# A change to a kernel

A Trainium2 kernel in raw Bass. Each change is traced through the code before it is run; then its result is given, and at the end why.

## The inputs

From the reference program:

~~~python
D_MODEL = 1024
BATCH = 1
SEQ = 256
DEPTH = 2
DEC_BATCH = 8
DEC_SEQ = 8
PAST_LEN = 2048
PAGE_SIZE = 128
PLE_DIM = 256
W_POOL = 512
POOL_WINDOWS = (2, 4, 8, 16)
N_POOL_GROUPS = 4
POOL_GROUP = W_POOL // N_POOL_GROUPS
POOL_BUF = max(POOL_WINDOWS) - 1
W_SCONV = 512
SCONV_K = 3
W_CCONV = 512
CCONV_K = 31
D_FF = 2816
N_BRANCH = 3
IN_COLS = W_POOL + 3 * W_SCONV + 2 * W_CCONV + N_BRANCH * D_MODEL
EPS = 1e-6
kernel_name = "hybrid_pool_shortconv_conformer_decoder_step"
~~~

The reference program's inputs, by name, type and shape:

~~~text
x_prompt: float32 [1, 256, 1024]
x_sample: float32 [8, 8, 1024]
p_prompt: float32 [2, 1, 256, 256]
p_sample: float32 [2, 8, 8, 256]
state_pool: float32 [2, 8, 15, 512]
state_sconv: float32 [2, 8, 2, 512]
state_cconv: float32 [2, 8, 30, 512]
g_f1_pre: float32 [2, 1024]
w_f1_gate: float32 [2, 1024, 2816]
w_f1_up: float32 [2, 1024, 2816]
w_f1_down: float32 [2, 2816, 1024]
g_f1_post: float32 [2, 1024]
g_mix_pre: float32 [2, 1024]
w_in: float32 [2, 1024, 6144]
pool_w: float32 [2, 4, 128, 128]
pool_scale: float32 [2, 512]
w_pool_out: float32 [2, 512, 1024]
sc_conv: float32 [2, 3, 512]
w_sc_out: float32 [2, 512, 1024]
cf_conv: float32 [2, 31, 512]
cf_conv_b: float32 [2, 512]
cf_ln_g: float32 [2, 512]
cf_ln_b: float32 [2, 512]
w_cf_out: float32 [2, 512, 1024]
w_o: float32 [2, 1024, 1024]
g_mix_post: float32 [2, 1024]
g_f2_pre: float32 [2, 1024]
w_f2_gate: float32 [2, 1024, 2816]
w_f2_up: float32 [2, 1024, 2816]
w_f2_down: float32 [2, 2816, 1024]
g_f2_post: float32 [2, 1024]
g_ple_pre: float32 [2, 1024]
w_ple_gate: float32 [2, 1024, 1024]
w_ple_proj: float32 [2, 256, 1024]
g_ple_post: float32 [2, 1024]
g_final: float32 [1024]
~~~

## The kernel

This version passes the check below. Parts that the changes do not touch are left out, as marked.

~~~python
from contextlib import ExitStack
import concourse.bass as bass
from concourse import mybir
F32 = mybir.dt.float32
F32R = mybir.dt.float32r
ALU = mybir.AluOpType
ACT = mybir.ActivationFunctionType
P = 128
DEPTH = 2
D = 1024
DFF = 2816
W = 512
PLE = 256
SEQ, NSEQ, SLEN = 256, 8, 8
T = SEQ + NSEQ * SLEN
TPAD = 384
DT, FT, WT, PT = D // P, DFF // P, W // P, PLE // P
EPS = 1e-6
CK, SK, WMAX = 31, 3, 16
CH, SH, AH = CK - 1, SK - 1, WMAX - 1
# ... lines 21 to 33 left out
HMAX = max(HALF.values())
# ... lines 35 to 58 left out
_COLS = [("g_f1_post", DT), ("g_mix_pre", DT), ("g_mix_post", DT), ("g_f2_pre", DT), ("g_f2_post", DT),
         ("g_ple_pre", DT), ("g_ple_post", DT), ("g_next", DT), ("pool_scale", WT), ("cf_conv_b", WT),
         ("cf_ln_g", WT), ("cf_ln_b", WT), ("sc_conv", SK * WT), ("cf_conv", CK * WT)]
COL = {n: sum(k for _, k in _COLS[:i]) for i, (n, _) in enumerate(_COLS)}
NCOL = sum(k for _, k in _COLS)
FIRST_G = DEPTH * NCOL
# ... lines 65 to 70 left out
def trunk(nc, x, par, side, early, w_proj, g_rows, streams, y, states):
    with ExitStack() as ctx:
        def sb(name, cols, dt=F32, where=ctx):
            return where.enter_context(nc.sbuf_tensor(name, [P, *cols], dt))
        def sem(name):
            return ctx.enter_context(nc.semaphore(name))
        raw = sb("raw", [4, HMAX])
        w_hi_sb = sb("w_hi_sb", [4, HMAX], F32R)
        w_lo_sb = sb("w_lo_sb", [4, HMAX], F32R)
        h = sb("h", [DT, T])
        x_hi = sb("x_hi", [DT, T], F32R)
        x_lo = sb("x_lo", [DT, T], F32R)
        f = sb("f", [DT, T])
        ga = sb("ga", [2, T])
        gb = sb("gb", [2, T])
        sg = sb("sg", [RING3, T])
        sq = sb("sq", [2, T])
        ssq = sb("ssq", [TPAD])
        rb = sb("rb", [T])
        pars = sb("pars", [NPAR])
        cur = sb("cur", [NCOL])
# ... lines 92 to 117 left out
        gate = sb("gate", [DT, T])
        ps = ctx.enter_context(nc.psum_tensor("ps", [P, 8, 512], F32))
        STATB = 7
        bc = ps[:, STATB, 64:64 + T]
        FIRST_BANKS = (4, 5, 6, 3)
# ... lines 123 to 136 left out
        SHORT_SUM = ps[:, 6, 0:T]
# ... lines 138 to 150 left out
        moved = sem("moved")
        squared = sem("squared")
        f_out = sem("f_out")
# ... lines 154 to 157 left out
        bc_full = sem("bc_full")
        rb_ready = sem("rb_ready")
        par_ready = sem("par_ready")
        step_t = sem("step_t")
        h_ready = sem("h_ready")
        xhi_ready = sem("xhi_ready")
        x0_hi = sem("x0_hi")
# ... lines 165 to 170 left out
        proj_hi_ready = sem("proj_hi_ready")
        proj_split = sem("proj_split")
        proj_done = sem("proj_done")
        proj_dve = sem("proj_dve")
# ... lines 175 to 180 stand in the diff
        swi = sem("swi")
        mid_ready = sem("mid_ready")
        glu_ready = sem("glu_ready")
        cv_ready = sem("cv_ready")
# ... lines 185 to 235 left out
        def v_f(L, n, m):
            return (L * 3 + n) * DT + m + 3
        def v_stat(L, name):
            return L * NSTAT + (1 if name is None else STAT[name] + 2)
        def v_bc(L, name):
            return L * len(SPREAD) + SPREAD.index(name) + 1
# ... lines 242 to 262 left out
        STEP = [ga[:, 0, :], ga[:, 1, :], gb[:, 0, :], gb[:, 1, :]]
        CHASE_SQ = [bg[:, i, :] for i in range(WT)] + [cc[:, i, :] for i in range(WT)]
# ... lines 265 to 281 left out
                return tail[:, m, :, :].rearrange("p a t -> p (a t)")
            return t[:, 4 * c + m, b * P:(b + 1) * P]
        POOL_X = (2, 4, 6)
        win_flat = win[:, :, :].rearrange("p k w -> p (k w)")
# ... lines 286 to 291 stand in the diff
            def load_x(c):
                k = slice(2 * c, 2 * c + 2)
                sp.dma_start(h[:, k, :], x.rearrange("p (k t) -> p k t", t=T)[:, k, :]).then_inc(x_in[c], 16)
            def load_first(half, cols, signal):
                n = HALF["f1_up"]
                src = streams["f1_up"][half // 2, :, :].rearrange("p (h n) -> p h n", h=2)
                sp.dma_start(raw[:, half, cols], src[:, half % 2, cols]).then_inc(signal, 16)
            def load_pair(L, ph, pair):
                src = streams[ph]
                for s in range(2):
                    sp.wait_ge(w_lo, L * NHALF + 4 * (PAIR0[ph] + pair) + 2 * s + 2)
                    row = (L * PAIRS[ph] + pair) * 2 + s
                    sp.dma_start(raw[:, 2 * s:2 * s + 2, 0:HALF[ph]],
                                 src[bass.ds(row, 1), :, :].rearrange("a p (h n) -> (a p) h n", h=2)
# ... lines 306 to 320 left out
            for L in range(DEPTH):
# ... lines 322 to 325 left out
                for ph, n, _ in PHASES:
# ... lines 327 to 330 left out
                    if ph == "wo":
                        sp.wait_ge(moved, v_moved(L, "out1", DT - 1))
# ... lines 333 to 351 left out
        def _(pe):
            WARM_SIG, WARM_ROOT, WARM_X = 6, 3, 9
            WARM_FIRST, WARM_SECOND = 12, 2
            def products(out, w, n, rhs_hi, rhs_lo, start, stop):
                whi, wlo = w_hi_sb[:, w, n:n + P], w_lo_sb[:, w, n:n + P]
                pe.matmul(out, whi, rhs_hi, start=start, stop=False, skip_group_check=True)
                pe.matmul(out, whi, rhs_lo, start=False, stop=False, skip_group_check=True)
                return pe.matmul(out, wlo, rhs_hi, start=False, stop=stop, skip_group_check=True)
            def wait_half(L, ph, pair, j):
                pe.wait_ge(w_lo, v_half(L, ph, pair, j) + 4)
            def pair_of_x(L, ph, pair, moved0, between={}, stat=None, banks_free=False, xl=None, inside={}):
                for j in range(4):
# ... lines 364 to 366 left out
                    else:
                        pe.wait_ge(moved, moved0 + j - 4)
                    for k in range(DT):
                        if xl is not None and j == 0:
                            pe.wait_ge(x_ready, xl + k + 1)
                        if (j, k) in inside:
                            inside[j, k](L, stat)
                        mm = products(ps[:, j, 0:T], j, k * P, x_hi[:, k, :], x_lo[:, k, :], k == 0, k == DT - 1)
# ... lines 375 to 377 left out
            def first_pair(L, ph, xl, new_hi):
                def wait_hi(k):
                    n, at, b = new_hi
                    if k == 0:
# ... lines 382 to 399 stand in the diff
                        pe.wait_ge(x_lo_pool, v_pool_x(new_hi[1], new_hi[0], k))
                    else:
# ... lines 402 to 408 stand in the diff
                    pe.wait_ge(proj_act, (L + 1) * PROJ_ACT)
                for k in range(DT):
                    if ph == "pg" and k == 5 and L == LAST:
                        turn_h(0)
# ... lines 413 to 418 stand in the diff
            def turn_h(i):
                if CHUNKS[i][1] is None:
                    pe.wait_ge(tails, 1)
                for m in range(4):
                    mm = pe.transpose(ps[:, HT_BANK[i], m * P:(m + 1) * P], tokens_of(h, H_TAIL, m, i), ident[:, :])
                mm.then_inc(turned, 1)
            def turn_rest_of_h(L, _):
                pe.wait_ge(moved, v_moved(L, "pg", 2))
# ... lines 427 to 432 left out
            def keep_warm(n, cols=T):
                for _ in range(n):
                    pe.matmul(ps[:, FIRST_BANKS[2], 0:cols], pw_hi[:, 0:P], p_hi[:, 0:cols], start=True, stop=True)
            def sums(L, name):
# ... lines 437 to 442 left out
                if tailed:
                    if name == "post4":
                        keep_warm(WARM_ROOT)
                    pe.wait_ge(squared, v_sq(L, name, n - 1))
# ... lines 447 to 451 left out
            def wide_sums(L, name):
                pe.wait_ge(summed, v_sq(L, name, (WT if name == "ln" else DT) - 1))
                pe.matmul(bc, ones[:, :], ssq[:, 0:T], start=True, stop=True).then_inc(stat_full, 1)
            def spread(L, name):
# ... lines 456 to 459 left out
                mm.then_inc(bc_full, 1)
# ... lines 461 to 522 left out
            def last_post4():
# ... lines 524 to 529 left out
                pe.wait_ge(moved, v_moved(L, "pg", 5))
# ... lines 531 to 538 left out
                pe.wait_ge(squared, v_sq(L, "post4", DT - 1))
# ... lines 540 to 546 left out
            def last_sums():
                pe.wait_ge(root_ready, v_stat(LAST, "post4"))
                pe.wait_ge(fold_ready, 2)
                pe.wait_ge(moved, v_moved(LAST, "pg", DT - 1))
                for i, (b, c) in enumerate(CHUNKS):
# ... lines 552 to 555 left out
                    mm = pe.matmul(ps[:, STATB, b:b + 1], (fold if c is None else ident)[:, :], acc[:, i:i + 1],
                                   start=i == 0, stop=i >= 2, skip_group_check=True)
                mm.then_inc(stat_full, 1)
            pe.wait_ge(moved, 4)
            warm(WARM_FIRST)
            pe.wait_ge(const_ready, 6)
            for L in range(DEPTH):
                if L == 0:
                    very_first_pair()
                else:
                    first_pair(L, "f1_up", L * NX, (3, L - 1, "b4"))
                pair_of_x(L, "f1_up", 1, v_moved(L, "f1_up", 4), banks_free=True,
                          inside={(0, 5): wide_sums} if L else {(0, 2): wide_sums})
                with pe.Fori(2, PAIRS["f1_up"]) as i:
# ... lines 570 to 579 stand in the diff
                        pair_of_x(L, ph, i, v_moved(L, ph, 4 * i))
                pe.wait_ge(yb_ready, L * WT + WT)
                narrow(L, "out0", WT, y0_hi, y0_lo)
                pair_of_x(L, "gate1", 0, v_moved(L, "gate1", 0))
                def pool_products(L, _):
                    pe.wait_ge(pw_split, L * 2 + 4)
                    for g in range(WT):
                        pe.wait_ge(pm_ready, L * WT + g + 1)
                        if g == 3:
                            pe.wait_ge(moved, v_moved(L, "gate1", 4))
# ... lines 590 to 595 left out
                pe.wait_ge(moved, v_moved(L, "poolw", WT - 1))
                narrow(L, "out1", WT, y0_hi, y0_lo)
                pe.wait_ge(ln_sum, L * (WT - 1) + WT - 1)
                pe.matmul(bc, meanw[:, :], pmf[:, :], start=True, stop=True).then_inc(ln_mean, 1)
# ... lines 600 to 604 left out
                for j in range(2):
                    wait_half(L, "wo", 0, j)
                    pe.wait_ge(moved, v_moved(L, "out2", 8) + j - 4)
                    for k in range(DT - 2):
                        if j == 0:
                            pe.wait_ge(x_ready, v_x(L, "m", k))
                        products(ps[:, j, 0:T], j, k * P, x_hi[:, k, :], x_lo[:, k, :], k == 0, False)
                pe.wait_ge(x_ready, v_x(L, "m", DT - 1))
# ... lines 613 to 616 left out
                for j in (2, 3):
                    wait_half(L, "wo", 0, j)
                    pe.wait_ge(moved, v_moved(L, "out2", 8) + j - 4)
# ... lines 620 to 662 left out
        def _(act):
            def split(L, ph, pair, j):
# ... lines 665 to 668 left out
                act.activation(w_hi_sb[:, j, 0:n], raw[:, j, 0:n], ACT.Copy).then_inc(w_hi, 1)
            def square(src, L, name, m, par):
                act.wait_ge(summed, v_sq(L, name, m - 2))
                act.activation(sq[:, par, :], src, ACT.Square).then_inc(squared, 1)
            def finish_root(L, name):
                act.wait_ge(stat_full, v_stat(L, name))
                twice = 4.0 if name in ("post1", "post3") else 1.0
                width = W if name == "ln" else D
                e = eps[:, 1:2] if twice == 4.0 else eps[:, 0:1]
                act.activation(root[:, :], ps[:, STATB, 0:3], ACT.Sqrt, bias=e, scale=twice / width).then_inc(root_ready, 1)
            def wide_root(L, name):
                act.wait_ge(stat_full, v_stat(L, name))
                e, scale = (eps[:, 1:2], 4.0 / D) if name == "post3" else (eps[:, 0:1], 1.0 / (W if name == "ln" else D))
                act.activation((pmf if name == "ln" else rb)[:, :], bc, ACT.Sqrt, bias=e, scale=scale).then_inc(root_ready, 1)
            def keep_rb(L, name):
                act.wait_ge(bc_full, v_bc(L, name))
                act.activation(rb[:, :], bc, ACT.Copy).then_inc(rb_ready, 1)
            def output(src, L, name, m, par, gain):
                square(src, L, name, m, par)
                act.activation(f[:, bass.ds(m, 1), :] if not isinstance(m, int) else f[:, m, :], src, ACT.Copy,
                               scale=cur[:, bass.ds(COL[gain] + m, 1)] if not isinstance(m, int)
                               else cur[:, COL[gain] + m:COL[gain] + m + 1]).then_inc(f_out, 1)
            def last_output(src, L, name, m, par, gain, nxt):
                square(src, L, name, m, par)
                act.activation(f[:, m, :], src, ACT.Copy, scale=cur[:, COL[gain] + m:COL[gain] + m + 1]).then_inc(f_out, 1)
                finish_root(L, name)
                split(*nxt, 3)
# ... lines 696 to 701 stand in the diff
                        keep_product(L, q)
# ... lines 703 to 721 stand in the diff
                act.activation(HT[i], ps[:, HT_BANK[i], :], ACT.Copy).then_inc(h_kept, 1)
            def gain(L, q):
                c = COL["g_ple_post"] + q
                act.activation(f[:, q, :], gate[:, q, :], ACT.Copy, scale=cur[:, c:c + 1]).then_inc(gained, 1)
# ... lines 726 to 738 left out
            def sigmoid(out, src, L, ph, n):
                act.wait_ge(moved, v_moved(L, ph, n))
                act.activation(out, src, ACT.Sigmoid).then_inc(sig, 1)
# ... lines 742 to 747 left out
            def down_step(L, ph, nxt, pair, prev_pair, name, gain, last=False):
                for j in range(4):
                    if j >= 2:
                        act.wait_ge(halves_done, v_half(L, ph, prev_pair, j) + 4)
                        if j == 3 and last:
                            last_output(ps[:, 1, 0:T], L, name, DT - 1, 1, gain, (L, nxt, pair))
                            break
                        output(ps[:, j % 2, 0:T], L, name, 2 * prev_pair + j % 2, j % 2, gain)
                    split(L, nxt, pair, j)
            def ffn(L, up, dn, after, name, gain):
                up_step(L, up, up, 1, 0, split_from=4)
                if up == "f1_up":
                    act.wait_ge(early_in, L * 16 + 16)
                    act.activation(p_hi[:, :], p_raw, ACT.Copy).then_inc(pw_hi_ready, 1)
                    act.activation(pw_hi[:, :], pw_raw, ACT.Copy).then_inc(pw_hi_ready, 1)
                with act.Fori(2, PAIRS[up]) as i:
                    up_step(L, up, up, i, i - 1)
                up_step(L, up, dn, 0, PAIRS[up] - 1)
                if up == "f2_up":
                    act.wait_ge(proj_in, L * 16 + 16)
                    act.wait_ge(halves_done, v_half(L, up, PAIRS[up] - 1, 3) + 4)
                    act.activation(proj_hi, proj_raw, ACT.Copy).then_inc(proj_hi_ready, 1)
# ... lines 770 to 775 stand in the diff
                k = next(tap_of_3, None)
                if k is None:
                    return
                if k == 1:
# ... lines 780 to 783 left out
                c = COL["cf_conv"] + k * WT + 3
                for i in range(2):
                    op = act.activation(tok(i, sg[:, k % RING3, :]), part(i, cbuf, CH, 3, k), ACT.Copy, scale=cur[:, c:c + 1])
                op.then_inc(prod3, 1)
            def gates(L, ph, group, name, m0, nxt, pair):
                for j in range(4):
                    split(L, nxt, pair, j)
                    sigmoid(gate[:, m0 + j, :], ga[:, j % 2, :], L, group, j)
                    product3(L)
            def first_x(m):
                act.activation(x_hi[:, m, :], h[:, m, :], ACT.Copy,
                               scale=pars[:, FIRST_G + m:FIRST_G + m + 1]).then_inc(xhi_ready, 1)
            def first_split(j, cols, come, signal):
                act.wait_ge(come, 16)
                act.activation(w_hi_sb[:, j, cols], raw[:, j, cols], ACT.Copy).then_inc(signal, 1)
            def first_square(m):
                if m >= 2:
                    act.wait_ge(summed, m - 1)
                act.activation(sq[:, m % 2, :], h[:, m, :], ACT.Square).then_inc(squared, 1)
# ... lines 803 to 820 left out
            for L in range(DEPTH):
# ... lines 822 to 852 left out
                for j in range(4):
                    split(L, "out1", 0, j)
                    sigmoid(gate[:, 4 + j, :], ga[:, j % 2, :], L, *(("gate1", 4 + j) if j < 2 else ("gate1b", j - 2)))
                    if j == 1:
                        for g in range(WT):
                            act.wait_ge(poolw_done, L * WT + g + 1)
                            act.activation(y0_hi[:, g, :], POOLW_OUT[g], ACT.Copy,
                                           scale=cur[:, COL["pool_scale"] + g:COL["pool_scale"] + g + 1]).then_inc(ya_hi, 1)
# ... lines 861 to 873 left out
                for t in range(WT):
                    act.wait_ge(ln_step, L * 3 * WT + WT + t + 1)
                    act.activation(sg[:, t, :], cc[:, t, :], ACT.Sigmoid,
                                   scale=cur[:, COL["cf_ln_g"] + t:COL["cf_ln_g"] + t + 1],
# ... lines 878 to 942 left out
            for i in range(2):
                act.wait_ge(hg_ready, i + 1)
                b = CHUNKS[i][0]
                act.activation(HG[i], HG[i], ACT.Copy, scale=rinv[:, b:b + 1]).then_inc(y_act, 1)
# ... lines 947 to 951 left out
        def _(dve):
            def split(L, ph, pair, j):
                dve.wait_ge(w_hi, v_half(L, ph, pair, j))
                n = HALF[ph]
                dve.tensor_tensor(w_lo_sb[:, j, 0:n], raw[:, j, 0:n], w_hi_sb[:, j, 0:n].bitcast(F32),
                                  ALU.subtract).then_inc(w_lo, 1)
            def add_square(L, name, m, par, src=None):
                dve.wait_ge(squared, v_sq(L, name, m))
                first = isinstance(m, int) and m == 0
                src = sq[:, par, :] if src is None else src
                ends = name in TAILED and isinstance(m, int) and m == DT - 2
                if first:
                    dve.tensor_copy(ssq[:, 0:T], src).then_inc(summed, 1)
                else:
                    dve.wait_ge(summed, v_sq(L, name, m - 1))
                    dve.tensor_tensor(ssq[:, 0:T], ssq[:, 0:T], src, ALU.add).then_inc(summed, 2 if ends else 1)
# ... lines 968 to 970 left out
            def invert_all(L, name):
                dve.wait_ge(root_ready, v_stat(L, name))
                row = (pmf if name == "ln" else rb)[:, :]
                dve.reciprocal(row, row).then_inc(rinv_ready, 1)
            def keep_product(L, q):
                dve.wait_ge(proj_done, L * DT + q + 1)
                dve.tensor_copy(gate[:, q, :], ps[:, PROJ_BANKS[q], 0:T]).then_inc(early_dve if q < EARLY else proj_dve, 1)
            def ple_h(i):
                c = COL["g_ple_post"] + i
                dve.scalar_tensor_tensor(h[:, i, :], STEP[i % len(STEP)], cur[:, c:c + 1], h[:, i, :], ALU.mult, ALU.add).then_inc(h_ready, 1)
            def boundary(L, n, b, post, pre, gain, nxt):
# ... lines 982 to 1005 stand in the diff
                    keep_product(L, EARLY + 1)
                if n == 3:
                    split(*nxt, 1)
# ... lines 1009 to 1015 left out
                dve.wait_ge(bc_full, v_bc(L, post))
                if n < 3:
                    dve.wait_ge(f_out, v_f(L, n, DT - 2))
                step(0)
                new_h(0)
# ... lines 1021 to 1027 stand in the diff
                for i in range(2, DT):
                    step(i)
                    new_h(i)
                    if i - 1 not in POOL_X:
                        x_low(i - 1)
                x_low(DT - 1)
                split(*nxt, 3)
                for m in range(DT):
                    if m == DT // 2 and n != 2:
                        split(nxt[0], nxt[1], 1, 0)
                    add_square(L, pre, m, None, CHASE_SQ[m])
                if n == 2:
                    split(L, "pg", 1, 0)
# ... lines 1041 to 1050 left out
            def move(out, bank):
                dve.tensor_tensor(out, ps[:, bank, 0:T], rb[:, :], ALU.mult).then_inc(moved, 1)
            def up_step(L, ph, which, nxt, pair, prev_pair, banks, split_from=0):
                for j in range(4):
# ... lines 1055 to 1058 left out
                    move((ga, gb)[j % 2][:, g, :], banks[j])
                    if j >= split_from:
                        split(L, nxt, pair, j)
            def down_step(L, nxt, pair, prev_pair, name, last=False):
                for j in range(4):
                    if j == 2 or j == 3 and not (last and name in TAILED):
                        add_square(L, name, 2 * prev_pair + j % 2, j % 2)
                    if j < 3 or not last:
                        split(L, nxt, pair, j)
            def ffn(L, up, dn, after, which, name):
                up_step(L, up, which, up, 1, 0, FIRST_BANKS, split_from=3)
                if up == "f1_up":
                    dve.wait_ge(pw_hi_ready, L * 2 + 2)
                    dve.tensor_tensor(p_lo[:, :], p_raw, p_hi[:, :].bitcast(F32), ALU.subtract).then_inc(pw_split, 1)
                    dve.tensor_tensor(pw_lo[:, :], pw_raw, pw_hi[:, :].bitcast(F32), ALU.subtract).then_inc(pw_split, 1)
                with dve.Fori(2, PAIRS[up]) as i:
                    up_step(L, up, which, up, i, i - 1, range(4))
                up_step(L, up, which, dn, 0, PAIRS[up] - 1, range(4))
                if up == "f2_up":
                    dve.wait_ge(proj_hi_ready, L + 1)
                    dve.tensor_tensor(proj_lo, proj_raw, proj_hi.bitcast(F32), ALU.subtract).then_inc(proj_split, 1)
# ... lines 1080 to 1085 stand in the diff
                    dve.wait_ge(halves_done, v_half(L, ph, pair, j) + 4)
                    dve.wait_ge(sig, v_sig(L, sname, m0 + j - 2))
                    move(ga[:, j % 2, :], banks[j])
                    split(L, *nxt, j)
# ... lines 1090 to 1094 left out
            def long_taps(L, n):
                for _ in range(n):
                    k, t = next(todo)
                    c = COL["cf_conv"] + k * WT + t
# ... lines 1099 to 1101 left out
                    for i in range(2):
                        src = part(i, cbuf, CH, t, k)
                        before = tok(i, row if t == 3 else LONG_SUM[t])
                        dst = tok(i, row) if k == CK - 1 else before
                        if k == 0:
                            b = COL["cf_conv_b"] + t
                            if t == 2:
                                dve.wait_ge(tap, L * NTAP + 2 * TAP_AT[CK - 1, 0] + i + 1)
                            dve.tensor_scalar(dst, src, cur[:, c:c + 1], cur[:, b:b + 1], ALU.mult, ALU.add).then_inc(tap, 1)
                        else:
                            dve.wait_ge(tap, L * NTAP + 2 * TAP_AT[k - 1, t] + i + 1)
                            dve.scalar_tensor_tensor(dst, src, cur[:, c:c + 1], before, ALU.mult, ALU.add).then_inc(tap, 1)
            NC3 = (2 * SK + 1) * WT
            def short_conv(L, t):
                dve.wait_ge(cv_ready, L * WT + t + 1)
                for k in range(SK):
                    c = COL["sc_conv"] + k * WT + t
                    for i in range(2):
                        src, before = part(i, sbuf, SH, t, k), tok(i, SHORT_SUM)
                        dst = tok(i, f[:, t, :]) if k == SK - 1 else before
                        if k == 0:
                            if t:
                                dve.wait_ge(c3, L * NC3 + 2 * SK * (t - 1) + 2 * (SK - 1) + i + 1)
                            dve.tensor_scalar(dst, src, cur[:, c:c + 1], None, ALU.mult).then_inc(c3, 1)
# ... lines 1126 to 1128 left out
            def short_gate(L, t):
                dve.wait_ge(c3, L * NC3 + 2 * SK * (t + 1))
                dve.wait_ge(moved, v_moved(L, "bgate", t))
                dve.tensor_tensor(f[:, t, :], f[:, t, :], bg[:, t, :], ALU.mult).then_inc(c3, 1)
            dve.memset(ssq[:, T:TPAD], 0.0).then_inc(w_lo, 4)
            dve.memset(ones[:, :], 1.0).then_inc(moved, 4)
# ... lines 1135 to 1137 left out
            def first_split(j, cols, ready, value, signal):
                dve.wait_ge(ready, value)
                dve.tensor_tensor(w_lo_sb[:, j, cols], raw[:, j, cols], w_hi_sb[:, j, cols].bitcast(F32),
                                  ALU.subtract).then_inc(signal, 1)
            for p in (0, 1):
                for c in (2 * p, 2 * p + 1):
                    for m in (2 * c, 2 * c + 1):
                        dve.wait_ge(xhi_ready, m + 1)
                        dve.scalar_tensor_tensor(x_lo[:, m, :], h[:, m, :], pars[:, FIRST_G + m:FIRST_G + m + 1],
                                                 x_hi[:, m, :].bitcast(F32), ALU.mult, ALU.subtract).then_inc(x_ready, 1)
# ... lines 1148 to 1154 left out
            for L in range(DEPTH):
                todo = iter(TAPS)
                nxt_layer = (L + 1, "f1_up", 0) if L + 1 < DEPTH else None
                dve.wait_ge(x_ready, L * NX + DT)
                dve.tensor_copy(cur[:, :], pars[:, bass.ds(L * NCOL, NCOL)]).then_inc(par_ready, 1)
                dve.wait_ge(par_ready, L + 1)
                if L == 0:
                    split(0, "f1_up", 1, 0)
                keep_norm(L, 0, None, "f1_up")
                ffn(L, "f1_up", "f1_dn", "glu", 0, "post1")
                boundary(L, 0, "b1", "post1", "pre1", "g_mix_pre", (L, "glu", 0))
                keep_norm(L, 1, "pre1", "glu")
                for n, (ph, pair, nxt) in enumerate([("glu", 0, ("glu", 1)), ("glu", 1, ("short", 0)),
                                                     ("short", 0, ("short", 1)), ("short", 1, ("pool", 0))]):
                    for j in range(4):
# ... lines 1170 to 1176 stand in the diff
                            long_taps(L, 3 if n > 1 else (1, 3, 3, 3)[j])
                dve.wait_ge(hist_in, L * 6 + 6)
                for j in range(4):
                    dve.wait_ge(halves_done, v_half(L, "pool", 0, j) + 4)
                    dve.tensor_tensor(part(0, abuf, AH, j, AH), prompt(ps[:, j, 0:T]), prompt(rb), ALU.mult)
                    dve.tensor_tensor(part(1, abuf, AH, j, AH), sample(ps[:, j, 0:T]), sample(rb), ALU.mult).then_inc(moved, 1)
                    split(L, "bgate", 0, j)
                    long_taps(L, 3)
                for j in range(4):
                    dve.wait_ge(halves_done, v_half(L, "bgate", 0, j) + 4)
                    move(bg[:, j, :], j)
# ... lines 1188 to 1193 left out
                for j in range(4):
                    dve.wait_ge(halves_done, v_half(L, "out0", 0, j) + 4)
                    for m in (2 * j, 2 * j + 1):
                        dve.wait_ge(sig, v_sig(L, "gate0", m))
                        dve.tensor_tensor(f[:, m, :], ps[:, m % 4, 0:T], gate[:, m, :], ALU.mult).then_inc(moved, 1)
# ... lines 1199 to 1201 left out
                for j in range(4):
# ... lines 1203 to 1206 left out
                    if j == 1:
                        for g in range(WT):
                            dve.wait_ge(ya_hi, L * WT + g + 1)
                            c = COL["pool_scale"] + g
                            dve.scalar_tensor_tensor(y0_lo[:, g, :], POOLW_OUT[g], cur[:, c:c + 1],
                                                     y0_hi[:, g, :].bitcast(F32), ALU.mult, ALU.subtract).then_inc(moved, 1)
# ... lines 1213 to 1304 left out
                if L == LAST:
                    dve.tensor_tensor(LAST_SQ[:, 0:T], gate[:, DT - 1, :], gate[:, DT - 1, :], ALU.mult)
                    dve.tensor_tensor(LAST_SQ[:, T:TPAD], gate[:, DT - 1, 2 * P:T], gate[:, DT - 1, 2 * P:T], ALU.mult).then_inc(squared, 1)
                else:
                    dve.tensor_tensor(sq[:, 1, :], gate[:, DT - 1, :], gate[:, DT - 1, :], ALU.mult).then_inc(squared, 1)
# ... lines 1310 to 1314 left out
            for i, (b, c) in enumerate(CHUNKS):
                dve.wait_ge(q_turned, i + 1)
                dve.scalar_tensor_tensor(HT[i], ps[:, QT_BANK[i], :], rinv[:, b:b + 1], HT[i], ALU.mult, ALU.add).then_inc(h_new, 1)
            dve.wait_ge(h_new, len(CHUNKS))
            dve.scalar_tensor_tensor(SQ_OUT_DVE, HT[4], 1.0, HT[4], ALU.mult, ALU.mult, accum_out=acc[:, 4:5]).then_inc(last_chunk_sq, 1)
# ... lines 1320 to 1322 left out
            for i in (2, 3, 4):
                b = CHUNKS[i][0]
                dve.scalar_tensor_tensor(HT[i], HT[i], rinv[:, b:b + 1], G_ROW[i], ALU.mult, ALU.mult).then_inc(y_dve, 1)
        @block.gpsimd
        def _(pool):
            def wait_alone(s, value):
                pool.wait_ge(s, value)
                pool.sem_inc(tick, 1)
            def hidden(L, ph, which, pair):
                for g in range(2):
                    m = 2 * pair + g
                    n = (L * 2 * FT + which * FT + m) * 3
                    pool.wait_ge(moved, v_moved(L, ph, 4 * pair + 2 * g + 1))
                    pool.tensor_tensor(gb[:, g, :], ga[:, g, :], gb[:, g, :], ALU.mult).then_inc(swi, 1)
                    pool.wait_ge(swi, n + 1)
                    pool.wait_ge(sig, v_sig(L, "f1" if which == 0 else "f2", m))
                    pool.tensor_tensor(gb[:, g, :], gb[:, g, :], sg[:, g, :], ALU.mult).then_inc(swi, 1)
                    wait_alone(swi, n + 2)
                    hi, lo = mid_hi[:, bass.ds(m, 1), :], mid_lo[:, bass.ds(m, 1), :]
                    pool.tensor_copy(hi, gb[:, g:g + 1, :]).then_inc(swi, 1)
# ... lines 1343 to 1351 stand in the diff
            def add3(L, n=1):
                for _ in range(n):
                    k = next(tap_of_3)
                    pool.wait_ge(prod3, L * (CK - 1) + k)
# ... lines 1356 to 1359 left out
                    pool.tensor_tensor(cc[:, 3, :], cc[:, 3, :], sg[:, k % RING3, :], ALU.add).then_inc(tap3, 1)
            def pooling(L, g):
                n = L * NPS + steps[g]
                w, wide = 2 << g, padded(AH)
                src, s = abuf[:, g, :], 0
                pool.wait_ge(moved, v_moved(L, "pool", g))
                for k in range(g + 1):
                    a, d = 2 * (1 << k) - 1, 1 << k
                    dst = win[:, k % 2, :]
                    pool.tensor_tensor(dst[:, a:wide], src[:, a:wide], src[:, a - d:wide - d], ALU.add).then_inc(pstep, 1)
# ... lines 1370 to 1373 left out
                    src = dst
                c = COUNTS + g * AH
                pool.tensor_tensor(src[:, AH:AH + w - 1], src[:, AH:AH + w - 1], pars[:, c:c + w - 1], ALU.mult).then_inc(pstep, 1)
                s += 1
                wait_alone(pstep, n + s)
                pool.tensor_scalar(src[:, AH:wide], src[:, AH:wide], 1.0 / w, None, ALU.mult).then_inc(pstep, 1)
# ... lines 1380 to 1382 left out
                pool.tensor_tensor(prompt(pmf), pad_prompt(src, AH, AH), pad_prompt(a, AH, AH), ALU.subtract).then_inc(pstep, 1)
                pool.tensor_tensor(sample(pmf), pad_sample(src, AH, AH), pad_sample(a, AH, AH), ALU.subtract).then_inc(pstep, 1)
# ... lines 1385 to 1390 left out
                pool.tensor_tensor(y1_lo[:, g, :], pmf[:, :], y1_hi[:, g, :].bitcast(F32), ALU.subtract).then_inc(pm_ready, 1)
# ... lines 1392 to 1504 left out
def _layout(i):
# ... lines 1506 to 1518 left out
    gate = lambda n: z[:, 6 * WT + n * DT:6 * WT + (n + 1) * DT]
# ... lines 1520 to 1533 left out
    for l in range(DEPTH):
        src = dict({n: i[n][l] for n, _ in _COLS if n != "g_next"}, g_next=nxt[l])
# ... lines 1536 to 1591 left out
~~~

## The check

Each version is built for the chip and then run in the instruction-level simulator with its race detector on. The run must end, and the outputs must be finite and agree with the reference within bounds. A version can fail by a data race, a semaphore race, a deadlock, NaN or inf, wrong values, a read of memory that it has not written, or a refusal by the build. The simulator fills memory that was never written with NaN and refuses most reads of bytes that still belong to an earlier tile. The race detector takes semaphore waits and drains, with what follows from them, as order. Queue order serves between TensorE's matmuls and transposes, except in the row-tile case below; on another engine it does not order a compute instruction's write after an earlier compute instruction's read, whatever the distance. It also counts as data races, when nothing orders them, two engines on one PSUM bank and 32-partition quadrant, reads included; two matmuls from different row tiles of one tiling mode into one bank and quadrant; and two Pool instructions in which different Q7 cores both read or both write the same 16 partitions, the cores being counted from each operand's start partition. A wait on an engine's compute instruction covers its earlier compute instructions. Most reads of SBUF or PSUM bytes last written under another tensor's name are refused, padding included.

## Change 1, to the kernel above

~~~diff
--- before.py
+++ after.py
@@ -175,6 +175,13 @@
         proj_act = sem("proj_act")
         ple_out = sem("ple_out")
         x_ready = sem("x_ready")
+        parts_hi = sem("parts_hi")
+        parts_lo = sem("parts_lo")
+        parts_done = sem("parts_done")
+        row_kept = sem("row_kept")
+        part_kept = sem("part_kept")
+        part_scaled = sem("part_scaled")
+        part_added = sem("part_added")
         gh_ready = sem("gh_ready")
         x_lo_pool = sem("x_lo_pool")
         sig = sem("sig")
@@ -286,6 +293,12 @@
         SCALED_H = {2: pmf[:, :], 4: win_flat[:, 0:T], 6: win_flat[:, T:2 * T]}
         def v_pool_x(L, n, m):
             return (L * 4 + n) * len(POOL_X) + POOL_X.index(m) + 1
+        def tile_at(n, i):
+            return (i + 1) % DT if n == 0 else i
+        H_PART, F_PART = 0, DT - 1
+        PART_BANKS = (2, 0, 1)
+        part_sum = [sg[:, j, :] for j in range(3)]
+        rinv_row = sg[:, 3, :]
         TAILED = ("post1", "post2", "post4")
         @block.sync
         def _(sp):
@@ -382,18 +395,25 @@
                         pe.wait_ge(x0_hi, at * 4 + n + 1)
                     else:
                         pe.wait_ge(xhi_ready, v_xhi(at, b, k))
+                n = new_hi[0]
+                last = DT - 2 if n == 0 else DT - 1
                 def with_hi(j, k):
-                    w = slice(k * P, (k + 1) * P)
+                    m = tile_at(n, k)
+                    w = slice(m * P, (m + 1) * P)
                     out = ps[:, FIRST_BANKS[j], 0:T]
-                    pe.matmul(out, w_hi_sb[:, j, w], x_hi[:, k, :], start=k == 0, stop=False, skip_group_check=True)
-                    pe.matmul(out, w_lo_sb[:, j, w], x_hi[:, k, :], start=False, stop=False, skip_group_check=True)
+                    pe.matmul(out, w_hi_sb[:, j, w], x_hi[:, m, :], start=n != 0 and k == 0, stop=False, skip_group_check=True)
+                    pe.matmul(out, w_lo_sb[:, j, w], x_hi[:, m, :], start=False, stop=False, skip_group_check=True)
                 def with_lo(j, k):
-                    return pe.matmul(ps[:, FIRST_BANKS[j], 0:T], w_hi_sb[:, j, k * P:(k + 1) * P], x_lo[:, k, :],
-                                     start=False, stop=k == DT - 1, skip_group_check=True)
+                    m = tile_at(n, k)
+                    return pe.matmul(ps[:, FIRST_BANKS[j], 0:T], w_hi_sb[:, j, m * P:(m + 1) * P], x_lo[:, m, :],
+                                     start=False, stop=k == last, skip_group_check=True)
                 for j in range(3):
                     wait_half(L, ph, 0, j)
                 for k in range(DT):
                     wait_hi(k)
+                    if k > last:
+                        pe.wait_ge(x_ready, xl + k + 1)
+                        break
                     for j in range(3):
                         with_hi(j, k)
                     if k in POOL_X:
@@ -402,7 +422,7 @@
                         pe.wait_ge(x_ready, xl + k + 1)
                     for j in range(3):
                         mm = with_lo(j, k)
-                        if k == DT - 1:
+                        if k == last:
                             mm.then_inc(halves_done, 1)
                 wait_half(L, ph, 0, 3)
                 if ph == "pg":
@@ -413,6 +433,12 @@
                         turn_h(1)
                     mm = products(ps[:, FIRST_BANKS[3], 0:T], 3, k * P, x_hi[:, k, :], x_lo[:, k, :], k == 0, k == DT - 1)
                 mm.then_inc(halves_done, 1)
+            def h_part(L, ph, j):
+                wait_half(L, ph, 0, j)
+                pe.wait_ge(parts_lo, 2 * L + 2)
+                products(ps[:, FIRST_BANKS[j], 0:T], j, 0, x_hi[:, H_PART, :], x_lo[:, H_PART, :], True, False)
+            def f_part(L, ph, j):
+                products(ps[:, PART_BANKS[j], 0:T], j, 0, x_hi[:, F_PART, :], x_lo[:, F_PART, :], True, True).then_inc(parts_done, 1)
             def warm(n):
                 for _ in range(n):
                     pe.matmul(ps[:, 0, 0:P], ones[:, :], ones[:, :], start=True, stop=True)
@@ -570,10 +596,15 @@
                     pair_of_x(L, "f1_up", i, v_moved(L, "f1_up", 4 * i))
                 down(L, "f1_dn", v_moved(L, "f1_up", 4 * PAIRS["f1_up"] - 3), 0, 0)
                 sums(L, "post1")
-                keep_warm(WARM_ROOT)
+                h_part(L, "glu", 0)
                 spread(L, "post1")
-                keep_warm(WARM_X, T // 2)
+                for j in (1, 2):
+                    h_part(L, "glu", j)
+                pe.wait_ge(f_out, v_f(L, 0, DT - 1))
+                for j in range(3):
+                    f_part(L, "glu", j)
                 first_pair(L, "glu", v_x(L, "b1", -1), (0, L, "b1"))
+                pe.wait_ge(part_kept, 3 * L + 3)
                 pair_of_x(L, "glu", 1, v_moved(L, "glu", 4), stat="pre1", banks_free=True, inside={(0, 5): wide_sums})
                 for ph in ("short", "pool", "bgate", "gate0"):
                     for i in range(PAIRS[ph]):
@@ -696,6 +727,9 @@
             def keep_product(L, q):
                 act.wait_ge(proj_done, L * DT + q + 1)
                 act.activation(gate[:, q, :], ps[:, PROJ_BANKS[q], 0:T], ACT.Copy).then_inc(early_act if q < EARLY else proj_act, 1)
+            def keep_part(L, j):
+                act.wait_ge(parts_done, 3 * L + j + 1)
+                act.activation(part_sum[j], ps[:, PART_BANKS[j], 0:T], ACT.Copy).then_inc(part_kept, 1)
             def chase(L, n, pre, gain):
                 if n == 1:
                     for q in range(1, EARLY):
@@ -703,19 +737,28 @@
                 if n == 2:
                     for q in range(DT - PROJ_ACT, DT):
                         keep_product(L, q)
+                if n == 0:
+                    act.wait_ge(bc_full, v_bc(L, "post1"))
+                    act.activation(rinv_row, bc, ACT.Copy).then_inc(row_kept, 1)
+                    keep_part(L, 0)
                 for m in range(1, DT + 1):
                     if m < DT:
                         act.wait_ge(h_ready, L * 4 * DT + n * DT + m + 1)
+                        if n == 0 and tile_at(n, m) == F_PART:
+                            act.wait_ge(parts_done, 3 * L + 3)
                         if n == 2:
                             act.wait_ge(proj_done, x_over_proj(L, m))
-                        act.activation(x_hi[:, m, :], h[:, m, :], ACT.Copy,
-                                       scale=cur[:, COL[gain] + m:COL[gain] + m + 1]).then_inc(xhi_ready, 1)
+                        t = tile_at(n, m)
+                        act.activation(x_hi[:, t, :], h[:, t, :], ACT.Copy,
+                                       scale=cur[:, COL[gain] + t:COL[gain] + t + 1]).then_inc(xhi_ready, 1)
                         if m in POOL_X:
-                            act.activation(SCALED_H[m], h[:, m, :], ACT.Copy,
-                                           scale=cur[:, COL[gain] + m:COL[gain] + m + 1]).then_inc(gh_ready, 1)
+                            act.activation(SCALED_H[m], h[:, t, :], ACT.Copy,
+                                           scale=cur[:, COL[gain] + t:COL[gain] + t + 1]).then_inc(gh_ready, 1)
                     else:
                         act.wait_ge(h_ready, L * 4 * DT + n * DT + m)
-                    act.activation(CHASE_SQ[m - 1], h[:, m - 1, :], ACT.Square).then_inc(squared, 1)
+                    act.activation(CHASE_SQ[m - 1], h[:, tile_at(n, m - 1), :], ACT.Square).then_inc(squared, 1)
+                    if n == 0 and m < 3:
+                        keep_part(L, m)
             def keep_turned(n):
                 i = HT_ORDER[n]
                 act.wait_ge(turned, n + 1)
@@ -770,6 +813,11 @@
                 act.preload_act_table(ACT.Sqrt)
                 with act.Fori(1, PAIRS[dn]) as i:
                     down_step(L, dn, dn, i, i - 1, name, gain)
+                if up == "f1_up":
+                    c = COL["g_mix_pre"]
+                    act.activation(x_hi[:, H_PART, :], h[:, 0, :], ACT.Copy, scale=cur[:, c:c + 1]).then_inc(parts_hi, 1)
+                    act.wait_ge(f_out, v_f(L, 0, 0))
+                    act.activation(x_hi[:, F_PART, :], f[:, 0, :], ACT.Copy, scale=cur[:, c:c + 1]).then_inc(parts_hi, 1)
                 down_step(L, dn, after, 0, PAIRS[dn] - 1, name, gain, last=True)
             tap_of_3 = iter(range(1, CK))
             def product3(L):
@@ -982,24 +1030,27 @@
                 g = COL[gain]
                 before = L * 4 * DT + n * DT
                 def step(i):
+                    t = tile_at(n, i)
                     if i >= len(STEP):
                         dve.wait_ge(h_ready, before + i - len(STEP) + 1)
-                    if i == DT - 1 and n < 3:
-                        dve.wait_ge(f_out, v_f(L, n, i))
-                    dve.tensor_tensor(STEP[i % len(STEP)], (f if n < 3 else gate)[:, i, :], bc, ALU.mult).then_inc(step_t, 1)
+                    if t == DT - 1 and n < 3:
+                        dve.wait_ge(f_out, v_f(L, n, t))
+                    dve.tensor_tensor(STEP[i % len(STEP)], (f if n < 3 else gate)[:, t, :], bc, ALU.mult).then_inc(step_t, 1)
                 def new_h(i):
+                    t = tile_at(n, i)
                     dve.wait_ge(step_t, before + i + 1)
                     if n < 3:
-                        dve.tensor_tensor(h[:, i, :], h[:, i, :], STEP[i % len(STEP)], ALU.add).then_inc(h_ready, 1)
+                        dve.tensor_tensor(h[:, t, :], h[:, t, :], STEP[i % len(STEP)], ALU.add).then_inc(h_ready, 1)
                     else:
                         ple_h(i)
                 def x_low(m):
+                    t = tile_at(n, m)
                     if m == 0:
                         dve.wait_ge(x0_hi, L * 4 + n + 1)
                     else:
                         dve.wait_ge(xhi_ready, v_xhi(L, b, m))
-                    dve.scalar_tensor_tensor(x_lo[:, m, :], h[:, m, :], cur[:, g + m:g + m + 1],
-                                             x_hi[:, m, :].bitcast(F32), ALU.mult, ALU.subtract
+                    dve.scalar_tensor_tensor(x_lo[:, t, :], h[:, t, :], cur[:, g + t:g + t + 1],
+                                             x_hi[:, t, :].bitcast(F32), ALU.mult, ALU.subtract
                                              ).then_inc(x_ready, 2 if m - 1 in POOL_X else 1)
                 if n == 2:
                     keep_product(L, EARLY)
@@ -1021,7 +1072,8 @@
                 dve.wait_ge(h_ready, before + 1)
                 if n == 2:
                     dve.wait_ge(proj_done, x_over_proj(L, 0))
-                dve.tensor_scalar(x_hi[:, 0, :], h[:, 0, :], cur[:, g:g + 1], None, ALU.mult).then_inc(x0_hi, 1)
+                t = tile_at(n, 0)
+                dve.tensor_scalar(x_hi[:, t, :], h[:, t, :], cur[:, g + t:g + t + 1], None, ALU.mult).then_inc(x0_hi, 1)
                 step(1)
                 x_low(0)
                 new_h(1)
@@ -1080,6 +1132,12 @@
                 down_step(L, dn, 1, 0, name)
                 with dve.Fori(2, PAIRS[dn]) as i:
                     down_step(L, dn, i, i - 1, name)
+                if up == "f1_up":
+                    c = COL["g_mix_pre"]
+                    for n, (src, t) in enumerate(((h, H_PART), (f, F_PART))):
+                        dve.wait_ge(parts_hi, 2 * L + n + 1)
+                        dve.scalar_tensor_tensor(x_lo[:, t, :], src[:, 0, :], cur[:, c:c + 1],
+                                                 x_hi[:, t, :].bitcast(F32), ALU.mult, ALU.subtract).then_inc(parts_lo, 1)
                 down_step(L, after, 0, PAIRS[dn] - 1, name, last=True)
             def gate_step(L, ph, group, pair, nxt, sname, m0, banks=range(4), taps=(), short=False):
                 for j in range(4):
@@ -1170,7 +1228,14 @@
                         dve.wait_ge(halves_done, v_half(L, ph, pair, j) + 4)
                         if j % 2 == 0 and n > 0:
                             dve.wait_ge(glu_ready if n < 3 else cv_ready, L * WT + (2 * n - 2 if n < 3 else 0) + j // 2 + 1)
-                        move((ga, gb)[j % 2][:, j // 2, :], FIRST_BANKS[j] if n == 0 else j)
+                        if n == 0 and j < 3:
+                            both = (ga, gb)[j % 2][:, j // 2, :]
+                            dve.wait_ge(part_scaled, 3 * L + j + 1)
+                            dve.tensor_tensor(both, ps[:, FIRST_BANKS[j], 0:T], part_sum[j], ALU.add).then_inc(part_added, 1)
+                            dve.wait_ge(part_added, 3 * L + j + 1)
+                            dve.tensor_tensor(both, both, rb[:, :], ALU.mult).then_inc(moved, 1)
+                        else:
+                            move((ga, gb)[j % 2][:, j // 2, :], FIRST_BANKS[j] if n == 0 else j)
                         if n or j >= 3:
                             split(L, *nxt, j)
                         if n >= 1:
@@ -1343,9 +1408,14 @@
                     pool.wait_ge(swi, n + 3)
                     pool.tensor_tensor(lo, gb[:, g:g + 1, :], hi.bitcast(F32), ALU.subtract).then_inc(mid_ready, 1)
             def boundary_x(L, n):
-                for m in POOL_X:
+                for j, m in enumerate(POOL_X):
+                    t = tile_at(n, m)
                     wait_alone(gh_ready, v_pool_x(L, n, m))
-                    pool.tensor_tensor(x_lo[:, m, :], SCALED_H[m], x_hi[:, m, :].bitcast(F32), ALU.subtract).then_inc(x_lo_pool, 1)
+                    pool.tensor_tensor(x_lo[:, t, :], SCALED_H[m], x_hi[:, t, :].bitcast(F32), ALU.subtract).then_inc(x_lo_pool, 1)
+                    if n == 0:
+                        wait_alone(row_kept, L + 1)
+                        wait_alone(part_kept, 3 * L + j + 1)
+                        pool.tensor_tensor(part_sum[j], part_sum[j], rinv_row, ALU.mult).then_inc(part_scaled, 1)
             NPS = sum(g + 1 + 3 + 1 + 1 for g in range(WT))
             steps = [sum(k + 1 + 5 for k in range(g)) for g in range(WT)]
             tap_of_3 = iter(range(1, CK))
~~~

### Trace

1. Hunks in order.
 - Seven new semaphores: parts_hi, parts_lo, parts_done, row_kept, part_kept, part_scaled, part_added.
 - `tile_at(n, i)`, H_PART 0, F_PART 7, PART_BANKS (2, 0, 1), with part_sum and rinv_row laid over sg[:, 0..3, :].
 - first_pair: for n == 0, tiles come in rotated order, start=False throughout, last = 6, and a break at k = 7.
 - PE: `h_part` into FIRST_BANKS 4, 5, 6 and `f_part` into banks 2, 0, 1.
 - The PE schedule after `sums(L, "post1")`: warm matmuls removed, h_part and f_part added, and a wait on part_kept.
 - ACT: `keep_part`, a copy of bc into rinv_row, a rotated chase, and x_hi[:, 0] and x_hi[:, 7] written during f1_dn.
 - DVE boundary: rotated step, new_h and x_low.
 - DVE ffn: x_lo[:, 0] and x_lo[:, 7].
 - DVE glu pair 0: add part_sum, then multiply by rb.
 - Pool: rotated boundary_x, and part_sum scaled by rinv_row.

2. Arithmetic. For n == 0, indices 0..7 map to tiles 1, 2, 3, 4, 5, 6, 7, 0. h_part adds W0·(g·h0) and f_part forms W0·(g·f0). Pool multiplies the latter by rinv and DVE adds it. Since new h0 = h0 + f0·rinv, the sum for tile 0 is g·h0 + g·f0·rinv, as wanted. Multiplication by rb follows. The algebra is right.

3. Is a tile of the first three halves lost at the break? `last` is 6, so k = 0..6 covers tiles 1..7 and tile 0 comes from h_part and f_part. At k = 6 `stop` is true and three halves_done increments go out, as before. With k = 6 in POOL_X the x_lo_pool wait comes before with_lo(6). At k = 7 wait_hi(7) and x_ready `xl + 8` are still waited for, so the j = 3 products read all eight finished tiles. Bank 3 still gets its start at k == 0. Closed.

4. Accumulation flags. h_part calls products with start=True, stop=False, whose first matmul carries the start flag. The Trainium skill's PSUM page says such a matmul clears the written bits of its bank and quadrants, and later matmuls without it add where the bits are set. Between h_part(2) on bank 6 and first_pair come only f_part on banks 2, 0, 1 and the waits. h_part(0) on bank 4 precedes spread, which writes bank 7 as far as its printed lines show. Closed.

5. x_hi[:, 0] and x_hi[:, 7] written early. Could f1_up matmuls still read them? By then ACT has waited on halves_done for f1_dn halves, and matmuls complete in program order. f[:, 0, :] was written by ACT's own output with prev_pair 0, in Fori trip i = 1; `act.wait_ge(f_out, v_f(L, 0, 0))` has value 3 at L = 0, the same numbering as the existing waits. DVE waits parts_hi 1 and 2 at L = 0 and 3 and 4 at L = 1. PE waits parts_lo 2, then 4. Closed.

6. Overwriting those tiles. Tile 7 of x_hi gets its final value at chase index m = 6, where ACT first waits `parts_done, 3 * L + 3`, so all f_part matmuls have read it. x_low(6) is left to Pool (6 is in POOL_X), and gh_ready follows the ACT writes. Tile 0 is written at m = 7, after that wait, and PE queue order puts h_part before f_part, so h_part's reads are done as well. x_lo[:, 0] follows through xhi_ready. Closed.

7. Deadlock? h_part(0) waits for glu half 0, split by ACT and DVE inside the last down_step, before the boundary. Halves 1 and 2 are also split there (`j < 3 or not last`). f_part waits f_out for tile 7, which ACT issues in last_output before finish_root. Its parts_done feeds keep_part after bc_full. DVE step(0) needs no part. Pool needs row_kept and part_kept, both from ACT. ACT's m = 6 wait needs only f_part. No cycle appears.

8. Banks 2, 0, 1. The outputs of f1_dn are read by ACT from banks 0 and 1; PE's f_out wait for tile 7 covers those reads. ACT's keep_part reads follow parts_done. Pair 1 of glu reuses banks 0..3 only after `pe.wait_ge(part_kept, 3 * L + 3)`, where the counts are 3 and 6. Closed for these banks.

9. Bank 7. `bc = ps[:, STATB, 64:64 + T]` lies in bank 7 on all partitions. The new ACT lines for n == 0 are `act.wait_ge(bc_full, v_bc(L, "post1"))` and `act.activation(rinv_row, bc, ACT.Copy).then_inc(row_kept, 1)`. DVE in boundary n = 0 runs `dve.wait_ge(bc_full, v_bc(L, post))`, waits f_out for tile 6, and step(0) issues `dve.tensor_tensor(STEP[0], f[:, 1, :], bc, ALU.mult)`. Both reads take the same bank and the same quadrants, released by the same semaphore. Does anything put one before the other?

10. Candidate orders. The DVE waits before step(0) are bc_full and f_out, and f_out for tile 6 is raised before ACT's copy. row_kept is waited for only by Pool in boundary_x, whose product raises part_scaled, and DVE waits on that only in glu pair 0, after the whole boundary. In the other direction, ACT's wait before the copy is bc_full, raised by PE before any DVE step. Its first h_ready wait comes at m = 1, after the copy. Left-out DVE lines 1009 to 1015 are unchanged and cannot name row_kept; they stand before the printed bc_full wait, which ACT's copy also needs. Step(1) and later steps read bc with no wait on the copy either: h_ready and x0_hi come from DVE. Through xhi_ready a late step may be ordered, yet step(0) is not.

11. Weight of this. The Trainium skill's PSUM page states that a ScalarE read with a VectorE read on one bank and quadrant raises a collision. The check counts it, reads included. The pair exists at L = 0 on every schedule, since no order links it.

12. The rest, briefly. Pool operands part_sum and rinv_row are in SBUF, legal for GpSimd, and its wait on row_kept covers the write. DVE's `both` is written, waited on through part_added, then scaled. x_lo for glu has no other unordered writer in the printed lines.

13. Forecast: the arithmetic, counts and progress hold, while ACT's copy of bc and DVE's step(0) read bank 7 with nothing between them. The first fault should be reported as a PSUM bank conflict, a data race.

Verdict before the run: it fails with a data race (chance of passing: 5 in 100).

### Result

The version failed with a data race.

~~~text
PsumBankConflict: PSUM bank conflict (core 0): DVE READ(ps) and the earlier Activation READ(ps) both use PSUM bank 7, partitions 0-31, and nothing orders them: the earlier instruction is Activation instruction #129 and engine DVE is only synchronized with Activation instructions through #127.
Prior Instruction I-7236 : ACT Activation wait:S[bc_full]>=1 out=[dt.float32@sg_set+960:[[1280, 128], [1, 320]]] in=[dt.float32@ps_set+3648:[[4096, 128], [1, 320]], 0, 1, 0] func=ActivationFunctionType.Copy  update:S[row_kept]++1
Current Instruction I-9232 : DVE TensorTensor wait:S[f_out]>=9 out=[dt.float32@ga_set:[[640, 128], [1, 320]]] in=[dt.float32@f_set+320:[[2560, 128], [1, 320]], dt.float32@ps_set+3648:[[4096, 128], [1, 320]]] op=AluOpType.mult  update:S[step_t]++1
~~~

## Trying a fix

Steps 9 and 10 found this fault: Activation #129, I-7236, copies `bc` into `rinv_row` while DVE I-9232, step(0), reads bank 7 after `S[f_out]>=9`. DVE is synchronized only through Activation #127. A DVE wait on `row_kept` ahead of step(0) must cover the copy, and it covers all later steps too.

~~~diff
--- before.py
+++ after.py
@@ -1066,4 +1066,6 @@
                     split(*nxt, 2)
                 dve.wait_ge(bc_full, v_bc(L, post))
+                if n == 0:
+                    dve.wait_ge(row_kept, L + 1)
                 if n < 3:
                     dve.wait_ge(f_out, v_f(L, n, DT - 2))
~~~

`row_kept` rises once per layer, so L + 1 names this layer's copy, and every DVE read of `bc` in boundary 0 then follows it. The copy needs `bc_full` and earlier Activation work, not a DVE step, so no cycle appears. PE's later write of bank 7 follows `part_kept`, which covers the copy. The remaining risk is a second fault hidden by the first, likely in left-out users of `sg` or of the part banks. Chance of passing: 82 in 100.

The patched version passed the check.

The check found no other fault behind the first; the patched version was not run on a chip. That the copy needs no DVE step rests partly on left-out ACT lines, among them the call of `chase`; the run, which ended, supports it. The patch cures the fault, and it gives up the overlap of ACT's copy with step(0), a part the change did not depend on. The wait is not the only possible cure: the copy could instead stand in `chase` after the `h_ready` wait of m = DT, which follows every step. No run tested that.

## Why change 1 failed

The rule that decides the case comes from the check's text: two engines on one PSUM bank and quadrant need an order between them, reads included. Before the change the n == 0 chase had no ACT read of `bc`, so DVE's steps had that row to themselves.

A chip could be harmed too. The Trainium skill's PSUM page reports collisions and mostly wrong data when ScalarE and VectorE reads overlap there.

The trace in hindsight. The forecast was right. Step 10 decided it, after step 9 found the pair. Steps 9 and 10 hold on what the verdict rests on, but one remark in step 10 is too wide.

Its "Step(1) and later steps read bc with no wait on the copy either" holds only for steps 1 and 2, and its "a late step may be ordered" can be sharpened: `x_low(1)` waits on `xhi_ready` after step(2), so step(3) and later are ordered behind the copy, while steps 0 to 2 are not. Step 4 leaned partly on the left-out lines of `spread`. Step 10 argued soundly around left-out DVE lines. The patched version keeps the `h_part` and `f_part` scheme whole, and its pass supports steps 2 to 8 in the simulator. With the new DVE wait, step(0) needs ACT's copy; no deadlock came of it.

To carry over. When a change gives a second engine a read in a PSUM bank and quadrant that another engine already reads, check that some wait or drain, or what follows from them, orders the two reads, whichever bytes they take. One semaphore that releases both orders neither, and a wait on an increment the new reader's engine raised before that read does not cover it.
